# A change to a kernel

A Trainium2 kernel in raw Bass. Each change is traced through the code before it is run; then its result is given, and at the end why.

## The inputs

From the reference program:

~~~python
D_MODEL = 1024
BATCH = 1
SEQ = 512
DEPTH = 1
HEAD_DIM = 64
ATT_WIDTH = D_MODEL // 2
RWKV_WIDTH = D_MODEL - ATT_WIDTH
ATT_HEADS = ATT_WIDTH // HEAD_DIM
RWKV_HEADS = RWKV_WIDTH // HEAD_DIM
MIX_WIDTH = ATT_WIDTH + RWKV_WIDTH
DILATED_PATTERNS = ((128, 1), (512, 4), (2048, 16))
DECAY_LORA = 64
AAA_LORA = 64
GATE_LORA = 128
SHIFT_WIDTH = 3 * RWKV_WIDTH + DECAY_LORA + AAA_LORA + GATE_LORA
IN_WIDTH = 3 * ATT_WIDTH + SHIFT_WIDTH
PEER_N_KEYS = 128
PEER_N_EXPERTS = PEER_N_KEYS * PEER_N_KEYS
PEER_HEADS = 8
PEER_KEY_DIM = 256
PEER_TOPK = 16
PEER_TOKEN_BLOCK = 128
NORM_EPS = 1e-6
LNX_EPS = 64e-5
MASK_VALUE = -1e30
RET_W = 3 * D_MODEL // 8
RET_HEADS = RET_W // HEAD_DIM
HGRN_W = 3 * D_MODEL // 8
HGRN_HEADS = HGRN_W // HEAD_DIM
HGRN_DK = HEAD_DIM
GLA_W = D_MODEL // 4
GLA_HEADS = GLA_W // HEAD_DIM
GLA_DK = HEAD_DIM // 2
GLA_QK = GLA_HEADS * GLA_DK
GLA_GATE_RANK = 16
GLA_TAU = 16.0
D_MIX = RET_W + HGRN_W + GLA_W
CHUNK = 64
ROPE_BASE = 10000.0
def setup_inputs(seed=0):
    out = dict(first_inputs(seed))
    for name, value in second_inputs(seed + 1).items():
        if name != "x":
            out[name + "_2"] = value
    return out
def setup_inputs(seed=0):
    import zlib
    import numpy as np
    out = dict(_drawn_inputs(seed))
    spreads = {}
    factors = {'norm1_g': 4.017,
     'q_norm_g': 8.0,
     'k_norm_g': 8.0,
     'w_decay_up': 6.894,
     'k_k': 3.93,
     'k_a': 3.237,
     'lnx_g': 8.0,
     'lnx_b': 8.0,
     'norm2_g': 8.0,
     'peer_w_query': 3.061,
     'peer_sub_keys1': 3.006,
     'peer_sub_keys2': 3.229,
     'peer_u': 3.38,
     'peer_v': 3.004,
     'norm_mix_2': 5.812,
     'norm_ffn_2': 6.405,
     'ret_norm_2': 8.0,
     'hgrn_norm_2': 8.0,
     'gla_ba_2': 8.0,
     'gla_norm_2': 8.0,
     'router_group_b_2': 8.0,
     'router_expert_b_2': 34.868,
     'norm_final_2': 8.861}
    for name, (base, spread) in spreads.items():
        noise = np.random.default_rng([zlib.crc32(name.encode()), seed]).standard_normal(out[name].shape)
        drawn = base * np.exp(spread * noise) if base else spread * noise
        out[name] = jnp.asarray(drawn.astype(out[name].dtype))
    for name, factor in factors.items():
        out[name] = (out[name] * factor).astype(out[name].dtype)
    return out
~~~

## The kernel

This version passes the check below. Parts that the changes do not touch are left out, as marked.

~~~python
from contextlib import ExitStack
import math
import numpy as np
import concourse.bass as bass
from concourse import mybir
ALU = mybir.AluOpType
ACT = mybir.ActivationFunctionType
AX = mybir.AxisListType
F32 = mybir.dt.float32
F32R = mybir.dt.float32r
I32 = mybir.dt.int32
U32 = mybir.dt.uint32
P = 128
S = 512
TT = S // P
D = 1024
KD = D // P
# ... lines 18 to 24 left out
MOE_EXTRA = 16
MOE_PAIRS = (N_EXPERTS + MOE_EXTRA) // 2
MOE_PLAIN = N_EXPERTS - MOE_EXTRA
# ... lines 28 to 45 left out
RC = 64
# ... lines 47 to 100 left out
class Core:
    def __init__(self, nc, dram, ctx):
        self.nc, self.dram, self.ctx = nc, dram, ctx
        self.names = {}
        self.retired, self.cleared = [], []
        self.bank = [ctx.enter_context(nc.psum_tensor(f"bank{i}", [P, S], F32)) for i in range(8)]
# ... lines 107 to 110 left out
    def sems(self, ctx, *names):
        held = ExitStack()
        found = []
        for name in names:
            n = self.names[name] = self.names.get(name, 0) + 1
            found.append(held.enter_context(self.nc.semaphore(name if n == 1 else f"{name}_{n}")))
        ctx.callback(self.retire, found, held)
        return found if len(found) > 1 else found[0]
# ... lines 119 to 149 left out
RING = 3
class WeightRing:
    def __init__(self, core, items):
        self.core, self.items, self.issued = core, items, 0
        self.memory = ExitStack()
        self.slots = core.sb("weight_slots", [P, RING, KD * S], ctx=self.memory, side="right")
        self.loaded = [core.ctx.enter_context(core.nc.semaphore(f"weight_loaded{i}")) for i in range(RING)]
        self.used = core.ctx.enter_context(core.nc.semaphore("weight_used"))
    def view(self, i):
        n = self.items[i].shape[1]
        return self.slots[:, i % RING, 0:KD * n].rearrange("p (k n) -> p k n", k=KD)
# ... lines 161 to 170 stand in the diff
    return ap.unsqueeze(2).to_broadcast([ap.shape[0], ap.shape[1], n])
def tiled(ap, n):
    return ap.unsqueeze(1).to_broadcast([ap.shape[0], n, ap.shape[1]])
def allocate(core):
    nc = core.nc
    core.x = core.sb("x", [P, KD, S])
    core.vec = core.sb("vec", [P, NVEC])
    core.ident = core.sb("ident", [P, P])
    core.ones = core.sb("ones", [P, P])
    core.headones = core.sb("headones", [P, P])
    core.mod = core.sb("mod", [P, 12 * KD])
    core.gain = core.sb("gain", [P, 4 * KD])
    core.root = core.sb("root", [P, S])
    core.h_rows = nc.dram_tensor("h_rows_kept", (S, D), F32, kind="Internal").ap()
    core.x_kept = nc.dram_tensor("x_kept", (P, KD * S), F32, kind="Internal").ap()
    core.cond_kept = nc.dram_tensor("cond_kept", (1, D), F32, kind="Internal").ap()
    core.answered = nc.dram_tensor("answered", (2 * S, D), F32, kind="Internal").ap()
# ... lines 188 to 196 left out
class Modulation:
    FIRST, NEEDED, QUARTERS = 28, 16, 64
    def __init__(self, core, st):
        self.core, self.at, self.conds = core, {}, [None, core.sb("cond_2", [P, D], ctx=st)[:, :]]
        self.dotted, self.added = core.sems(st, "mod_dotted", "mod_added")
        self.parts_added, self.next = 0, 0
    def lend(self, st, first, last, slots):
        loaded = [self.core.sems(st, f"mod_loaded{i}") for i in range(len(slots))]
# ... lines 205 to 207 left out
    def load(self, sp, n):
        to, loaded, _, other = self.at[n]
        if other is not None:
            sp.wait_ge(self.dotted, 2 * (other + 1))
        sp.dma_start(to, self.core.dram["ada_rows"][n, :, :]).then_inc(loaded, 16)
# ... lines 213 to 219 left out
    def dot(self, dve, q):
        n, f = divmod(q, 2)
        rows, loaded, count, _ = self.at[n]
# ... lines 223 to 225 left out
        dve.scalar_tensor_tensor(out=row, in0=row, scalar=1.0, in1=self.conds[q // 48], op0=ALU.mult, op1=ALU.mult,
                                 accum_out=self.core.mod[:, q:q + 1]).then_inc(self.dotted, 1)
    def finish(self, dve, lo, hi, norms):
        core = self.core
        dve.wait_ge(self.dotted, hi)
        at = VEC_AT["ada_b"][0]
        dve.tensor_tensor(core.mod[:, lo:hi], core.mod[:, lo:hi], core.vec[:, at + lo:at + hi], ALU.add).then_inc(self.added, 1)
        self.parts_added += 1
        dve.wait_ge(self.added, self.parts_added)
        for j in norms:
            scale = 48 * (j // 2) + 24 * (j % 2) + 8
            g = ("norm1_g", "norm2_g", "norm_mix_2", "norm_ffn_2")[j]
            dve.scalar_tensor_tensor(out=core.gain[:, j * KD:(j + 1) * KD], in0=core.mod[:, scale:scale + KD], scalar=1.0,
                                     in1=core.col(g, 0, KD), op0=ALU.add, op1=ALU.mult).then_inc(self.added, 1)
# ... lines 240 to 252 stand in the diff
    def begin(self, sp, scaled):
        sp.wait_ge(self.kept, 16)
        sp.wait_ge(scaled, KD)
        sp.dma_start(self.cond, self.core.cond_kept.rearrange("a n -> (a n)").partition_broadcast(P)).then_inc(self.cond_loaded, 16)
    def load(self, sp, upto):
        for j in range(self.issued, min(upto, self.LAST - self.FIRST)):
            n, f = divmod(self.FIRST + j, 2)
            if j >= self.PLACES:
# ... lines 261 to 268 stand in the diff
        if c not in self.AT:
            return
        j = self.made
# ... lines 272 to 277 left out
        dve.scalar_tensor_tensor(out=row, in0=row, scalar=1.0, in1=self.cond, op0=ALU.mult, op1=ALU.mult,
                                 accum_out=self.core.mod[:, q:q + 1]).then_inc(self.dotted, 1)
    def finish(self, dve):
        core, lo, hi = self.core, self.FIRST, self.LAST
        at = VEC_AT["ada_b"][0]
        dve.wait_ge(self.dotted, hi - lo)
        dve.tensor_tensor(core.mod[:, lo:hi], core.mod[:, lo:hi], core.vec[:, at + lo:at + hi], ALU.add).then_inc(self.added, 1)
# ... lines 285 to 287 left out
def stage_first(core, zr, qk, v, h, m, bias, bias_loaded):
    nc, ring, x, bank = core.nc, core.ring, core.x, core.bank
# ... lines 290 to 303 left out
    gain, shift, rms = core.gain[:, 0:8], core.mod[:, 0:8], core.root
    with ExitStack() as st:
        r_hi, r_lo = [core.sb(n, [P, KD, S], F32R, ctx=st) for n in ("rhs_hi", "rhs_lo")]
# ... lines 307 to 321 left out
        r_upper, r_split, w_upper, w_split, chunk_used, bank_full = core.sems(
# ... lines 323 to 327 left out
        with nc.Block() as block:
# ... lines 329 to 405 left out
            def _(act):
# ... lines 407 to 413 left out
                def upper(c):
# ... lines 415 to 474 left out
            def _(dve):
# ... lines 476 to 481 left out
                def lower(c):
# ... lines 483 to 487 left out
                def shift_over(i):
                    _, at, tiles = PLAN[i]
                    for f in range(tiles):
                        u, ps = at + f, tile_bank(i, f)
# ... lines 492 to 556 left out
def stage_project(core, first, plan, rhs, only_dve=False, norm=None, root=None, router=None, ahead=None, later=None, rest=None):
    nc, ring = core.nc, core.ring
    items = tiles_of(core, first, plan)
# ... lines 560 to 565 left out
    with ExitStack() as st:
        r_hi, r_lo = [core.sb(n, [P, KD, S], F32R, ctx=st) for n in ("rhs_hi", "rhs_lo")]
        w_hi, w_lo = [core.sb(n, [P, CH, S], F32R, ctx=st) for n in ("w_hi", "w_lo")]
        r_upper, r_split, w_upper, w_split, chunk_used, act_emptied, dve_emptied = core.sems(
            st, "r_upper", "r_split", "w_upper", "w_split", "chunk_used", "act_emptied", "dve_emptied")
        low_summed, high_summed = core.sems(st, "low_rows_summed", "high_rows_summed")
        bank_full, scaled, shifted, squared, summed, logged = core.sems(st, "bank_full", "norm_scaled", "shifted", "squared", "norm_summed", "logged")
# ... lines 573 to 575 left out
        def evacuate(eng, i, mine, emptied):
            if i < len(items) - 1:
                eng.wait_ge(chunk_used, (i + 1) * KD)
            for f, rows, width, evac in items[i][1]:
                if mine(f):
                    if i == len(items) - 1:
                        eng.wait_ge(bank_full, f + 1)
                    evac(eng, core.bank[i % 2 * BANKS + f][0:rows, 0:width], f).then_inc(emptied, 1)
# ... lines 584 to 590 left out
        with nc.Block() as block:
            @block.sync
            def _(sp):
                core.clear_used(sp)
                if ahead is not None:
                    ahead.load(sp)
                    ring.load(sp, first + RING)
                    rest.keep_x(sp)
                    sp.wait_ge(r_split, KD)
                    ahead.load_restart(sp)
                if rest is not None:
# ... lines 602 to 609 stand in the diff
                if router is not None:
                    router.load(sp)
            @block.scalar
            def _(act):
                def upper(i, k):
                    c, w = i * KD + k, ring.view(first + i)
# ... lines 616 to 619 left out
                    act.activation(w_hi[:, c % CH, 0:w.shape[2]], w[:, k, :], ACT.Copy).then_inc(w_upper, 1)
                def row(k):
                    if norm is not None:
                        act.wait_ge(scaled, k + 1)
                        act.activation(rhs[:, k, :], rhs[:, k, :], ACT.Identity, bias=norm[1][:, k:k + 1]).then_inc(shifted, 1)
                        act.wait_ge(shifted, k + 1)
                    act.activation(r_hi[:, k, :], rhs[:, k, :], ACT.Copy).then_inc(r_upper, 1)
                def split(i, k):
# ... lines 628 to 642 left out
                if root is not None:
                    act.wait_ge(r_split, KD)
# ... lines 645 to 652 left out
                if router is not None:
                    act.wait_ge(r_split, KD)
# ... lines 655 to 659 left out
            def _(dve):
                def lower(i, k):
# ... lines 662 to 665 left out
                def row_lower(k):
                    dve.wait_ge(r_upper, k + 1)
                    dve.tensor_tensor(r_lo[:, k, :], rhs[:, k, :], r_hi[:, k, :].bitcast(F32), ALU.subtract).then_inc(r_split, 1)
                def split(i, k):
# ... lines 670 to 687 left out
                if root is not None:
                    for to, of in ((4, 5), (6, 7)):
                        dve.wait_ge(squared, of + 1)
                        dve.tensor_tensor(rhs[:, to, :], rhs[:, to, :], rhs[:, of, :], ALU.add).then_inc(high_summed, 1)
# ... lines 692 to 696 left out
            def _(pool):
                if root is not None:
                    pool.wait_ge(squared, 4)
                    for to, of in ((0, 1), (2, 3)):
                        pool.tensor_tensor(rhs[:, to, :], rhs[:, to, :], rhs[:, of, :], ALU.add).then_inc(low_summed, 1)
                    pool.wait_ge(low_summed, 2)
# ... lines 703 to 708 stand in the diff
            @block.tensor
            def _(pe):
                for i, (kind, tiles) in enumerate(items):
# ... lines 712 to 715 left out
                    for k in range(KD):
                        c = i * KD + k
                        if i == 0:
                            pe.wait_ge(r_split, k + 1)
                        pe.wait_ge(w_split, c + 1)
                        if k == KD - 1:
                            pe.sem_inc(ring.used, 1)
# ... lines 723 to 752 left out
def attention_bias(core, st):
    lent = core.ring.slots[:, 1:3, :].rearrange("p r n -> p (r n)")
    return ([lent[:, j * TT * S:(j + 1) * TT * S].rearrange("p (i t) -> p i t", i=TT) for j in range(BIASES)],
            core.sems(st, *[f"bias_loaded{j}" for j in range(BIASES)]))
def stage_attention(core, qk, v, att, m, bias, bias_loaded):
    nc, bank = core.nc, core.bank
# ... lines 759 to 762 left out
    with ExitStack() as st:
# ... lines 764 to 768 left out
        scored, biased, topped, raised, turned, copied, mixed, inverse, scaled, out_turned, stored, cond_kept = core.sems(
# ... lines 770 to 772 left out
        turn_bank = lambda u: bank[4 + u % 2]
        with nc.Block() as block:
# ... lines 775 to 859 left out
            def _(act):
                def copy_turned(u):
# ... lines 862 to 864 left out
                    act.activation(probT[:, u % 2, :, :], turn_bank(u)[:, :].rearrange("p (j t) -> p j t", j=TT), ACT.Copy).then_inc(copied, 1)
                def store(p):
                    act.wait_ge(out_turned, p + 1)
                    act.activation(att[:, p, :], bank[7][:, :], ACT.Copy).then_inc(stored, 1)
# ... lines 869 to 878 left out
def inputs_to_dram(inputs):
# ... lines 880 to 886 left out
    rows = lambda name: a[name][0]
    dram = {"vec": np.concatenate(cols, 1), "xT": a["x"][0].T, "positions": a["positions_2"]}
# ... lines 889 to 893 left out
        dram[name] = rows(src)
# ... lines 895 to 906 left out
    return {k: np.ascontiguousarray(v) for k, v in dram.items()}
def build(nc, dram, out):
    with ExitStack() as ctx:
        core = Core(nc, dram, ctx)
        cuts = lambda w, widths: [w[:, sum(widths[:i]):sum(widths[:i + 1])] for i in range(len(widths))]
        IN1 = [512, 512, 512, 512, 512, 512, 256]
# ... lines 913 to 922 stand in the diff
        first_block(core, 0, mixed)
        second_block(core, 13, mixed, out)
        core.give_back()
def first_block(core, first, mixed):
# ... lines 927 to 949 left out
def stage_rwkv_scan(core, zr, sig, a, kk, sel, restart, mixed, m):
    nc, bank = core.nc, core.bank
    R, K, V = 0, 4, 8
    ROUNDS, NC, NL = 8, S // RC, len(RLEVELS)
# ... lines 954 to 958 left out
    with ExitStack() as st:
# ... lines 960 to 966 left out
        lent = core.ring.slots[:, :, :].rearrange("p r (j t) -> p (r j) t", t=S)
        own = [work[:, i, :] for i in range(21)]
        lent = [lent[:, i, :] for i in range(8 * RING)]
# ... lines 970 to 973 left out
        ahat, y0, u_sb, states, gain = own[14:19]
# ... lines 975 to 1033 left out
        with nc.Block() as block:
# ... lines 1035 to 1057 left out
            def _(dve):
# ... lines 1059 to 1092 left out
                def gram(n, g):
# ... lines 1094 to 1100 left out
                    else:
                        to = (ka, m_rb[n % 2], m_rk[n % 2])[g - 2]
                        dve.tensor_tensor(units(to), out, tiled(mask_of(n, 0 if g == 2 else 1), 2 * TT), ALU.mult).then_inc(gram_out, 1)
                def level(n, l, h):
# ... lines 1105 to 1109 left out
                    to = columns(off[n % 2][l][:, h * 4 * RC:(h + 1) * 4 * RC], m, early).rearrange("p (i b) w -> p i b w", i=TT)
                    ps = compact(z_bank[h][:, 0:2 * RC], m).rearrange("p (i b) w -> p i b w", i=TT)
# ... lines 1112 to 1157 left out
                def norm(f):
# ... lines 1159 to 1207 left out
                for n in range(ROUNDS):
                    ahead = n + 1 < ROUNDS
# ... lines 1210 to 1617 left out
def stage_residual(core, first, src, gate, router=None, later=None):
    x = core.x
    def evac(half):
        def f(eng, psum, t):
            k = 4 * half + t
            return eng.scalar_tensor_tensor(out=x[:, k, :], in0=psum, scalar=gate[:, k:k + 1], in1=x[:, k, :],
                                            op0=ALU.mult, op1=ALU.add)
        return f
    stage_project(core, first, [("T", [evac(0)] * 4), ("T", [evac(1)] * 4)], src, only_dve=True, root=core.root if router is None else None, router=router, later=later)
# ... lines 1627 to 1635 left out
        self.rest = scratch[:, 0, 2 * N_KEYS:4 * N_KEYS].rearrange("p (a n) -> p a n", a=2)
# ... lines 1637 to 1748 left out
def stage_peer(core, first, mixed):
    nc, bank, x, ring = core.nc, core.bank, core.x, core.ring
    h2 = mixed
    DEPTH, AHEAD = 8, 2
    OWN, LENT = 7, 2
# ... lines 1754 to 1758 left out
    gain, shift = core.gain[:, 8:16], core.mod[:, 24:32]
# ... lines 1760 to 1764 left out
    LAST = 116
# ... lines 1766 to 1771 left out
    earlier = {n: mine[i - 1] if i else None for mine in users for i, n in enumerate(mine)}
    landed = {n: 16 * (i + 1) for mine in users for i, n in enumerate(mine)}
    with ExitStack() as st:
# ... lines 1775 to 1786 left out
        lent = ring.slots[:, (first + 2) % RING, :].rearrange("p (j d) -> p j d", j=LENT)
        rows = [own[:, j, :] for j in range(OWN)] + [lent[:, j, :] for j in range(LENT)]
        arrived = [core.ctx.enter_context(nc.semaphore(f"rows_arrived{j}")) for j in range(OWN + LENT)]
# ... lines 1790 to 1809 left out
        def shaped(u):
            kind = units[u][0]
            ps = unit_bank(u)
# ... lines 1813 to 2058 left out
def second_block(core, first, mixed, out):
    nc = core.nc
    with ExitStack() as st:
        zg = core.sb("zg", [P, 14, S], ctx=st)
        v = core.sb("v2", [P, TT, D], ctx=st)
        zt = core.sb("zt", [P, 9, S], ctx=st)
# ... lines 2065 to 2078 stand in the diff
class MixerAhead:
    HUGE = 2.0 ** 60
    TURN = 2.0 * math.pi
    C1 = 6.28125
# ... lines 2083 to 2092 stand in the diff
        self.logs = core.sb("log_decay", [P, 4, S], ctx=st)
        self.cos, self.sin = [core.sb(name, [P, S], ctx=st)[:, :] for name in ("cos", "sin")]
        self.lb = core.sb("lower_bound", [P, 3, 3], ctx=st)
        self.freq = core.sb("inv_freq", [P, 1], ctx=st)
        self.wa2 = core.sb("wa2", [16, P], ctx=st)
        self.low, self.u, self.turns, self.rot, self.restart = mixed[:, 0:3, :], mixed[:, 3:6, :], mixed[:, 5, :], mixed[:, 6, 0:P], mixed[:, 7, :]
        self.turned = [mixed[:, i, :] for i in range(6)]
        self.keys = zg[:, 3:6, :]
        (self.angles_loaded, self.wa_loaded, self.rot_loaded, self.restart_loaded, self.step_sem, self.lb_shift, self.lb_raised, self.sig_done, self.floored,
         self.u_full, self.u_biased, self.u_abs, self.u_logged, self.q_raised, self.reduced, self.turned_angle, self.logged, self.low_logged,
         self.sine_done, self.cosine_done, self.rot_full, self.rot_added) = core.sems(
# ... lines 2104 to 2106 left out
    def load(self, sp):
        dram = self.core.dram
        sp.dma_start(self.sin.bitcast(I32), dram["positions"].rearrange("a t -> (a t)").partition_broadcast(P)).then_inc(self.angles_loaded, 16)
        sp.dma_start(self.freq[:, :], dram["inv_freq"]).then_inc(self.angles_loaded, 16)
        sp.dma_start(self.wa2[:, :], dram["wa2"]).then_inc(self.wa_loaded, 16)
# ... lines 2112 to 2119 left out
    def on_scalar(self, act, c, emptied_by):
        core, zg, keys, logs, low, u = self.core, self.zg, self.keys, self.logs, self.low, self.u
# ... lines 2122 to 2134 left out
        if 29 <= c < 32:
            if c == 29:
                emptied_by(act, self.QUERIES)
            act.activation(zg[:, c - 29, :], zg[:, c - 29, :], ACT.Silu).then_inc(self.q_raised, 1)
# ... lines 2139 to 2154 left out
    def on_vector(self, dve, c, r_split, emptied_by):
        core, zg, zt, keys, logs, low, u, lb = self.core, self.zg, self.zt, self.keys, self.logs, self.low, self.u, self.lb
# ... lines 2157 to 2190 left out
        if 22 <= c < 25:
# ... lines 2192 to 2196 left out
            dve.sem_inc(self.floored, 1)
# ... lines 2198 to 2218 left out
        if 48 <= c < 51 or 54 <= c < 57:
            i = c - 48 if c < 51 else c - 51
            if i % 3 == 0:
                dve.wait_ge(self.turned_angle, 2)
                emptied_by(dve, self.ROT_QUERIES if i == 0 else self.ROT_KEYS)
            dve.tensor_tensor(self.turned[i], zt[:, i, :], sin, ALU.mult).then_inc(self.sine_done, 1)
        for i in range(6):
            if c == self.ROT_ADD[i]:
# ... lines 2227 to 2233 stand in the diff
        pool.wait_ge(self.turned_angle, 2)
        for i in range(6):
            pool.wait_ge(self.sine_done, i + 1)
            pool.tensor_tensor(self.zt[:, i, :], self.zt[:, i, :], self.cos, ALU.mult).then_inc(self.cosine_done, 1)
    def on_tensor(self, pe, c, act_emptied, n_act):
        bank = self.core.bank
        if c == 22:
            pe.wait_ge(self.wa_loaded, 16)
            pe.wait_ge(act_emptied, sum(n_act[:self.LOW_RANK + 1]))
            pe.matmul(bank[self.U_BANK][:, :], self.wa2[:, :], self.zg[0:16, 13, :], start=True, stop=True).then_inc(self.u_full, 1)
        if c == 48:
            pe.wait_ge(self.u_biased, 1)
        for i in range(6):
            if c == self.ROT_AT[i]:
                pe.wait_ge(self.sine_done, i + 1)
# ... lines 2249 to 2264 stand in the diff
        ret_total = core.sb("ret_total", [P, 3, NC], ctx=st)
        logs, restart = ahead.logs, ahead.restart
        vh = core.sb("v_heads", [P, 8, NC, HD], ctx=st)
        more = core.sb("mix_work", [P, 12, S], ctx=st)
        place = [lent[:, i * S:(i + 1) * S] for i in range(8)] + [more[:, i, :] for i in range(12)] + [core.root[:, :]]
# ... lines 2270 to 2274 left out
        keys = zg[:, 3:6, :]
        sq = [zg[:, 0, :], zg[:, 1, :], zg[:, 2, :], zg[:, 9, :], zg[:, 10, :], zg[:, 3, :], zg[:, 4, :], zg[:, 5, :]]
        ROWS = [3, 4, 5, 6, 7, 0, 1, 2]
        gates = [zg[:, 6, :], zg[:, 7, :], zg[:, 8, :], zg[:, 11, :], zg[:, 12, :], zt[:, 6, :], zt[:, 7, :], zt[:, 8, :]]
        GAINS = [("hgrn_norm_2", 0), ("hgrn_norm_2", 1), ("hgrn_norm_2", 2), ("gla_norm_2", 0), ("gla_norm_2", 1),
# ... lines 2280 to 2290 stand in the diff
        SCORES = 7 * GATED + 14
        def score_no(g, j, n=0):
            return 7 * g + j if g < GATED else 7 * GATED + 2 * j + n if g == GLA else SCORES + g - RET
        def rows_to(g):
            return g if g <= GLA else g + 1
        score_of = lambda g, n=0: score[(g + n) % 2]
        v_of = lambda g, n=0: vh[:, 3 + g + n if g <= GLA else g - RET, :, :].rearrange("p c d -> p (c d)")
# ... lines 2298 to 2302 left out
        Y_BANKS = lambda g, n: bank[5] if n else bank[7]
# ... lines 2304 to 2307 left out
        with nc.Block() as block:
            @block.sync
            def _(sp):
                core.clear_used(sp)
                def heads_of_v(first, last, sem):
                    for h in range(2):
                        for p in range(2):
                            src = v[half_rows(p), :, :].rearrange("p i (f h d) -> p i f h d", h=2, d=HD)[:, :, first:last, h, :]
                            dst = vh[half_rows(h), first:last, :, :].rearrange("q f (i p) d -> q i f p d", p=2)[:, :, :, p, :]
                            for i in range(TT):
                                sp.dma_start(dst[:, i, :, :], src[:, i, :, :]).then_inc(sem, 16)
                sp.dma_start(picks[:, :, :], core.dram["mix_picks"]).then_inc(picks_loaded, 16)
                heads_of_v(3, 8, v_first)
                sp.dma_start(within[:, :, :], core.dram["ret_within"]).then_inc(loaded, 16)
                sp.dma_start(query_decay[:, :, :], core.dram["ret_query"]).then_inc(loaded, 16)
# ... lines 2323 to 2328 stand in the diff
                sp.wait_ge(v_last, 256)
            @block.scalar
            def _(act):
                def exponents(g, l):
                    act.wait_ge(upper, NL * g + l + 1)
                    act.wait_ge(lower, NL * g + l + 1)
                    act.activation(dec[l % 3], dec[l % 3], ACT.Exp).then_inc(dec_raised, 1)
                def ends(g):
                    act.wait_ge(summed, 2 * g + 1)
                    if g >= 2:
                        act.wait_ge(stated, g - 1)
# ... lines 2340 to 2343 left out
                    act.activation(total[g % 2][:, :, 1:NC], tiled(cum[g % 2][:, 2 * RC - 1:S:RC], HD), ACT.Exp).then_inc(ends_raised, 1)
                def copy_keys(g):
                    for n in pairs(g):
                        width = NC * (32 if g == GLA else HD)
                        act.wait_ge(ke_turned, rows_to(g) + n + 1)
                        ps = bank[3 if g >= RET else 4 + n]
                        to = keN[g % 2]
                        act.activation(to[:, n * width:(n + 1) * width], ps[:, 0:width], ACT.Copy).then_inc(ke_copied, 1)
                def copy_rows(g):
                    for n in pairs(g):
                        j = rows_to(g) + n
# ... lines 2355 to 2374 stand in the diff
                for r in range(3):
                    spread = act.activation(by_column(dec[r]), tiled(ret_total[:, r, :], HD), ACT.Copy)
# ... lines 2377 to 2382 stand in the diff
                def logs_of(j):
                    act.wait_ge(rms_full, j + 1)
                    act.activation(sq[j], bank[SQUARE_BANKS[j]][:, :], ACT.Ln, scale=1.0 / HD, bias=1e-6).then_inc(rms_logged, 1)
                def roots_of(first, last):
                    for j in range(first, last):
# ... lines 2388 to 2409 left out
            def _(dve):
                def prepare(g):
                    source = logs[:, g, :]
                    if g >= 2:
                        dve.wait_ge(lower, NL * (g - 1))
                        dve.wait_ge(upper, NL * (g - 1))
                        dve.wait_ge(ends_raised, 3 * (g - 1))
                        dve.wait_ge(ke_turned, rows_to(g - 2) + 1)
                        dve.wait_ge(stated, g - 1)
# ... lines 2419 to 2461 left out
                def merge(g, j):
                    for n in pairs(g):
# ... lines 2464 to 2472 left out
                        else:
                            m = MIX_LEVELS[j - 1]
                            ps = bank[no % 4][:, 0:S // 2].rearrange("p (u b w) -> p u b w", u=NC, w=m)
                            to = columns(score_of(g, n), m, 1).rearrange("p (u b) w -> p u b w", u=NC)
# ... lines 2477 to 2531 left out
                for r in range(3):
# ... lines 2533 to 2535 left out
                    dve.tensor_tensor(units(qe[g % 2]), units(zt[:, r, :]), tiled(query_decay[:, r, :], NC), ALU.mult).then_inc(qe_ready, 1)
# ... lines 2537 to 2539 left out
                    if g == RET:
                        dve.wait_ge(y_full, rows_to(GLA) + 2)
# ... lines 2542 to 2553 left out
            def _(pe):
                def score_products(g, j):
# ... lines 2556 to 2560 left out
                    for n in pairs(g):
# ... lines 2562 to 2564 left out
                        to = bank[no % 4]
                        for c in range(NC):
                            for h in range(2):
                                r = quarter(2 * n + h) if g == GLA else half_rows(h)
                                k, q = chunk(keys_in, c, r), chunk(queries_in, c, r)
                                if j == 0:
                                    mm = pe.matmul(chunk(to, c, half_rows(h)), k, q, start=True, stop=True)
                                else:
# ... lines 2573 to 2579 stand in the diff
                        if 1 <= g < RET:
                            pe.wait_ge(ke_copied, g)
                        for c in range(NC):
                            for h in range(2):
                                if g == GLA:
                                    r = quarter(2 * n + h)
                                    mm = pe.matmul(to[half_rows(h), c * 32:c * 32 + 32], chunk(ke[g % 2], c, r), core.ident[r, r], start=True, stop=True)
# ... lines 2587 to 2590 left out
                def key_values(g):
                    pe.wait_ge(ke_copied, rows_to(g) + len(pairs(g)))
                    if g >= 1:
                        pe.wait_ge(stated, g)
                    pe.wait_ge(v_first if g < RET else v_last, 256)
                    for n in pairs(g):
                        for c in range(NC):
                            for h in range(2):
                                r = half_rows(h)
                                if g == GLA:
                                    k = keN[g % 2][r, n * 32 * NC + c * 32:n * 32 * NC + (c + 1) * 32]
                                    to = by_column(bank[6])[quarter(2 * n + h), :, c]
                                else:
                                    k, to = chunk(keN[g % 2], c, r), by_column(bank[6])[r, :, c]
                                mm = pe.matmul(to, k, chunk(v_of(g, n), c, r), start=True, stop=True)
                    mm.then_inc(kv_full, 1)
                def rows(g):
                    pe.wait_ge(stated, g + 1)
                    pe.wait_ge(qe_ready, g + 1)
                    pe.wait_ge(merged, SCORES + g - RET + 1 if g >= RET else score_no(g, NL, 1 if g == GLA else 0) + 1)
                    for n in pairs(g):
                        j = rows_to(g) + n
                        to = Y_BANKS(g, n)
                        if n == 0 and j >= 1:
                            pe.wait_ge(squared, j - (1 if g == RET else 0))
                        for c in range(NC):
                            for h in range(2):
                                r = half_rows(h)
                                pe.matmul(chunk(to, c, r), chunk(v_of(g, n), c, r), chunk(score_of(g, n), c, r), start=True, stop=c == 0)
                            for h in range(2):
                                if c >= 1:
                                    r = quarter(2 * n + h) if g == GLA else half_rows(h)
                                    mm = pe.matmul(chunk(to, c, half_rows(h)), by_column(states[g % 2])[r, :, c - 1], chunk(qe[g % 2], c, r), start=False, stop=True)
                        mm.then_inc(y_full, 1)
                def squares(j):
                    pe.wait_ge(squared, max(j, rows_to(RET) - 1) + 1)
# ... lines 2627 to 2631 left out
                def within_products(r):
                    for c in range(NC):
                        for h in range(2):
                            mm = pe.matmul(chunk(bank[r], c, half_rows(h)), chunk(zt[:, 3 + r, :], c, half_rows(h)), chunk(zt[:, r, :], c, half_rows(h)),
                                           start=True, stop=True)
                    mm.then_inc(scored, 1)
                for g in range(RET):
# ... lines 2639 to 2644 stand in the diff
                    key_values(g)
                pe.wait_ge(merged, SCORES)
                for r in range(3):
                    within_products(r)
                rows(GLA)
                turn_keys(RET)
# ... lines 2651 to 2656 left out
                pe.wait_ge(ke_copied, rows_to(RET + 1) + 1)
# ... lines 2658 to 2665 left out
class Router:
    def __init__(self, core):
        self.core = core
# ... lines 2669 to 2673 left out
        core = self.core
# ... lines 2675 to 2692 left out
        core = self.core
        self.gain, self.shift = gain, shift
# ... lines 2695 to 2703 left out
        self.earlier = core.sb("earlier", [P, P], ctx=st)
# ... lines 2705 to 2712 left out
    def load(self, sp):
        dram, loaded = self.core.dram, self.loaded
        sp.dma_start(self.w[:, :, :], dram["router_w"].rearrange("(k p) n -> p k n", p=P)).then_inc(loaded, 16)
        sp.dma_start(self.b[:, :], dram["router_b"].rearrange("a n -> (a n)").partition_broadcast(P)).then_inc(loaded, 16)
        sp.dma_start(self.iota[:, :], dram["iota16"]).then_inc(loaded, 16)
        sp.dma_start(self.earlier[:, :], dram["earlier"]).then_inc(loaded, 16)
        sp.dma_start(self.table[:, :], dram["dispatch"]).then_inc(loaded, 16)
        sp.dma_start(self.fold[:, :], dram["rw_eye"]).then_inc(loaded, 16)
        for m in range(MOE_FIRST):
            self.load_unit(sp, m, self.weights[:, m, :])
        sp.wait_ge(loaded, 96)
# ... lines 2724 to 2738 left out
        for to, of in ((0, 1), (2, 3)):
# ... lines 2740 to 2743 left out
        for n, (to, of) in enumerate(((4, 5), (6, 7))):
# ... lines 2745 to 2748 left out
    def score(self, pe, squares, x_ready, last):
        x, weighted, ones = self.core.x, self.weighted, self.sum_column
        lower, upper = self.score_bank[0:RC, :], self.score_bank[RC:P, :]
# ... lines 2752 to 2773 left out
def pair_order():
    plain, mixed = MOE_PLAIN // 2, MOE_EXTRA
    order = list(range(3))
    rest = iter(range(3, plain))
# ... lines 2778 to 2789 left out
def stage_experts(core, router, out, buf):
    nc, bank, T, N = core.nc, core.bank, MOE_T, MOE_PAIRS
    r = router
    iota, earlier, table = r.iota, r.earlier, r.table
# ... lines 2794 to 2800 left out
    def used(m):
        n, part = divmod(m, 2 * MOE_UNITS)
        return MOE_UNITS * n + part // 2 + 1
    with ExitStack() as st:
# ... lines 2805 to 2853 left out
        rows = r.weights[:, 0:TT, :].rearrange("p i (j d) -> p i j d", j=2)
# ... lines 2855 to 3244 left out
    dram = {k[3:]: nc.dram_tensor(k, a.shape, mybir.dt.from_np(a.dtype), kind="ExternalInput").ap() for k, a in arrays.items()}
# ... lines 3246 to 3249 left out
~~~

## The check

Each version is built for the chip and then run in the instruction-level simulator with its race detector on. The run must end, and the outputs must be finite and agree with the reference within bounds. A version can fail by a data race, a semaphore race, a deadlock, NaN or inf, wrong values, a read of memory that it has not written, or a refusal by the build. The simulator fills memory that was never written with NaN and refuses most reads of bytes that still belong to an earlier tile. The race detector takes semaphore waits and drains, with what follows from them, as order. Queue order serves between TensorE's matmuls and transposes, except in the row-tile case below; on another engine it does not order a compute instruction's write after an earlier compute instruction's read, whatever the distance. It also counts as data races, when nothing orders them, two engines on one PSUM bank and 32-partition quadrant, reads included; two matmuls from different row tiles of one tiling mode into one bank and quadrant; and two Pool instructions in which different Q7 cores both read or both write the same 16 partitions, the cores being counted from each operand's start partition. A wait on an engine's compute instruction covers its earlier compute instructions. Most reads of SBUF or PSUM bytes last written under another tensor's name are refused, padding included.

## Change 1, to the kernel above

~~~diff
--- before.py
+++ after.py
@@ -161,10 +161,12 @@
     def load(self, sp, upto):
         while self.issued < min(upto, len(self.items)):
             i = self.issued
+            self.issued += 1
+            if self.items[i] is None:
+                continue
             if i >= RING:
                 sp.wait_ge(self.used, i - RING + 1)
             sp.dma_start(self.view(i), self.items[i].rearrange("(k p) n -> p k n", p=P)).then_inc(self.loaded[i % RING], 16)
-            self.issued += 1
     def arrived(self, pe, i):
         pe.wait_ge(self.loaded[i % RING], 16 * (i // RING + 1))
 def repeat(ap, n):
@@ -240,13 +242,14 @@
             self.parts_added += 1
 class LaterModulation:
     FIRST, LAST, PLACES = 64, 96, 3
-    AT = list(range(14, 78, 2))
+    AT = [14 + 13 * j // 8 for j in range(32)]
     def __init__(self, core, st):
         self.core, self.made = core, 0
         flat_x = core.x[:, :, :].rearrange("p k t -> p (k t)")
         self.x, self.rows, self.cond = flat_x, [flat_x[:, i * D:i * D + D] for i in range(self.PLACES)], flat_x[:, self.PLACES * D:(self.PLACES + 1) * D]
         self.kept, self.back, self.cond_loaded, self.dotted, self.added = core.sems(st, "x_kept", "x_back", "cond_loaded", "later_dotted", "later_added")
         self.loaded = core.sems(st, *[f"later_loaded{i}" for i in range(self.PLACES)])
+        self.rejoined = core.sems(st, "rows_rejoined")
         self.issued = 0
     def keep_x(self, sp):
         sp.dma_start(self.core.x_kept, self.x).then_inc(self.kept, 16)
@@ -261,8 +264,12 @@
                 sp.wait_ge(self.dotted, j - self.PLACES + 1)
             sp.dma_start(self.rows[j % self.PLACES], self.core.dram["ada_rows"][n, :, f * D:f * D + D]).then_inc(self.loaded[j % self.PLACES], 16)
             self.issued = j + 1
+    def rejoin(self, pool, upper, lower, split):
+        pool.wait_ge(split, KD)
+        pool.wait_ge(self.dotted, self.LAST - self.FIRST)
+        for k in range(KD):
+            pool.tensor_tensor(self.core.x[:, k, :], upper[:, k, :].bitcast(F32), lower[:, k, :].bitcast(F32), ALU.add).then_inc(self.rejoined, 1)
     def return_x(self, sp):
-        sp.wait_ge(self.dotted, self.LAST - self.FIRST)
         sp.dma_start(self.x, self.core.x_kept).then_inc(self.back, 16)
         sp.wait_ge(self.back, 16)
     def dots(self, dve, c):
@@ -602,8 +609,7 @@
                     rest.begin(sp, scaled)
                     for i in range(len(plan)):
                         ring.load(sp, first + RING + i + 1)
-                        rest.load(sp, 4 * i + 4)
-                    rest.return_x(sp)
+                        rest.load(sp, 5 * i + 5)
                 ring.load(sp, first + len(plan) + RING)
                 if ahead is not None:
                     ahead.all_loaded(sp)
@@ -703,6 +709,8 @@
                     pool.tensor_tensor(rhs[:, 0, :], rhs[:, 0, :], rhs[:, 2, :], ALU.add).then_inc(low_summed, 1)
                 if ahead is not None:
                     ahead.on_pool(pool)
+                if rest is not None:
+                    rest.rejoin(pool, r_hi, r_lo, r_split)
                 if router is not None:
                     router.clear_columns(pool)
                     router.sum_rows(pool, rhs, squared)
@@ -913,10 +921,10 @@
         IN1_ORDER = [0, 1, 6, 3, 4, 5, 2]
         in1 = cuts(dram["w_in"], IN1)
         IN2 = [384] * 8 + [256, 256, 272]
-        IN2_ORDER = [5, 10, 4, 2, 0, 1, 6, 9, 8, 3, 7]
+        IN2_ORDER = [5, 10, 4, 2, 0, 1, 6, 8, 9, 3, 7]
         in2 = cuts(dram["w_in2"], IN2)
         core.ring = WeightRing(core, [in1[i] for i in IN1_ORDER] + cuts(dram["w_out"], [512] * 2)
-                               + cuts(dram["w_query"], [512] * 4) + [in2[i] for i in IN2_ORDER]
+                               + cuts(dram["w_query"], [512] * 4) + [in2[i] for i in IN2_ORDER] + [None]
                                + cuts(dram["w_out2"], [512] * 2))
         allocate(core)
         mixed = core.sb("mixed", [P, KD, S])
@@ -2065,14 +2073,16 @@
         into = lambda z, at, n: ("T", [copy_to(lambda f: z[:, at + f, :])] * n)
         rows = lambda at, n: ("N", copy_to(lambda t: v[:, t, at:at + n]))
         plan = [into(zg, 3, 3), ("T", [copy_to(lambda f: zg[:, 11 + f, :])] * 2 + [copy_to(lambda f: zg[0:16, 13, :])]), into(zg, 0, 3),
-                rows(0, 384), into(zt, 0, 3), into(zt, 3, 3), rows(384, 384), rows(768, 256), into(zg, 9, 2), into(zt, 6, 3), into(zg, 6, 3)]
+                rows(0, 384), into(zt, 0, 3), into(zt, 3, 3), rows(384, 384), into(zg, 9, 2), rows(768, 256)]
+        gate_tiles = [zt[:, 6 + f, :] for f in range(3)] + [zg[:, 6 + f, :] for f in range(3)]
+        rest = LaterModulation(core, st)
         ahead = MixerAhead(core, st, zt, zg, mixed)
-        stage_project(core, first, plan, mixed, norm=(core.gain[:, 16:24], core.mod[:, 48:56]), ahead=ahead, rest=LaterModulation(core, st))
-        stage_mixer(core, zt, zg, v, mixed, core.ring.slots[:, (first + len(plan) - 1) % RING, :], ahead)
+        stage_project(core, first, plan, mixed, norm=(core.gain[:, 16:24], core.mod[:, 48:56]), ahead=ahead, rest=rest)
+        stage_mixer(core, zt, zg, v, mixed, core.ring.slots[:, (first + len(plan) - 1) % RING, :], ahead, first + len(plan), gate_tiles, rest)
     with ExitStack() as st:
         router = Router(core)
         router.allocate(st, core.gain[:, 24:32], core.mod[:, 72:80])
-        stage_residual(core, first + 11, mixed, core.mod[:, 64:72], router)
+        stage_residual(core, first + 12, mixed, core.mod[:, 64:72], router)
         core.ring.memory.close()
         router.experts_semaphores()
         stage_experts(core, router, out, mixed)
@@ -2083,10 +2093,10 @@
     C2 = 0.0019350051879882812
     C3 = TURN - C1 - C2
     MAGIC = 12582912.0
-    KEYS, LOW_RANK, QUERIES, ROT_QUERIES, ROT_KEYS, GLA_QUERIES = 0, 1, 2, 4, 5, 8
-    ROT_AT = [64, 65, 68, 69, 72, 78]
-    ROT_BANK = [2, 3, 2, 3, 7, 7]
-    ROT_ADD = [69, 70, 73, 74, 77, 83]
+    KEYS, LOW_RANK, QUERIES, ROT_QUERIES, ROT_KEYS, GLA_QUERIES = 0, 1, 2, 4, 5, 7
+    ROT_AT = [57, 58, 61, 62, 65, 66]
+    ROT_BANK = [6, 7, 6, 7, 6, 7]
+    ROT_ADD = [62, 63, 66, 67, 70, 71]
     U_BANK = 3
     def __init__(self, core, st, zt, zg, mixed):
         self.core, self.zt, self.zg = core, zt, zg
@@ -2227,7 +2237,7 @@
                 dve.wait_ge(self.rot_full, i + 1)
                 dve.wait_ge(self.cosine_done, i + 1)
                 dve.tensor_tensor(zt[:, i, :], core.bank[self.ROT_BANK[i]][:, :], zt[:, i, :], ALU.add).then_inc(self.rot_added, 1)
-        if c == 79:
+        if c == 71:
             emptied_by(dve, self.GLA_QUERIES)
             step(dve.tensor_scalar(zg[:, 9, :], zg[:, 9, :], 32 ** -0.5, None, ALU.mult))
     def on_pool(self, pool):
@@ -2249,16 +2259,21 @@
                 if i == 0:
                     pe.wait_ge(self.rot_loaded, 16)
                 if i >= 2:
-                    pe.wait_ge(self.rot_added, i - 1 if i < 5 else 5)
+                    pe.wait_ge(self.rot_added, i - 1)
                 pe.matmul(bank[self.ROT_BANK[i]][:, :], self.rot[:, :], self.turned[i], start=True, stop=True).then_inc(self.rot_full, 1)
-        if c == 80:
-            pe.wait_ge(self.rot_added, 4)
 def flat(ap):
     return ap.rearrange("p a t -> p (a t)")
-def stage_mixer(core, zt, zg, v, mixed, lent, ahead):
+def stage_mixer(core, zt, zg, v, mixed, lent, ahead, first, gate_tiles, rest):
     nc, bank = core.nc, core.bank
     NC, NL = S // RC, len(MIX_LEVELS)
     GATED, GLA, RET, UNITS = 3, 3, 4, 7
+    ring = core.ring
+    GATE_BANK, GATES, WIDTH, ITEM = bank[5], 2 * len(gate_tiles), S // 2, len(gate_tiles)
+    gate_begin = lambda g, j: min(4 * 7 * g + 4 * j if g < GLA else 4 * 7 * GLA + 2 * j, GATES * KD)
+    gate_steps = lambda g, j: range(gate_begin(g, j), gate_begin(g, j + 1))
+    last_slot = {n // KD: 7 * g + j for g in range(RET) for j in range(7) for n in gate_steps(g, j)}
+    gate_half = lambda u: slice(u % 2 * WIDTH, u % 2 * WIDTH + WIDTH)
+    assert len(last_slot) == GATES and gate_begin(GLA, 7) == GATES * KD
     with ExitStack() as st:
         picks = core.sb("mix_picks", [P, 1 + NL, RC], U32, ctx=st)
         within, query_decay, key_decay = [core.sb(name, [P, 3, RC], ctx=st) for name in ("ret_within", "ret_query", "ret_key")]
@@ -2280,11 +2295,11 @@
                  ("ret_norm_2", 0), ("ret_norm_2", 1), ("ret_norm_2", 2)]
         (loaded, v_first, v_last, zeroed, gates_raised, summed, upper, lower, dec_raised, ends_raised, q_ready, k_ready, qe_ready, ke_ready,
          scored, merged, ke_turned, ke_copied, kv_full, stated, y_full, y_copied, squared, rms_full, rms_logged, rms_raised, scaled, gated,
-         totals_spread, picks_loaded) = core.sems(
+         totals_spread, picks_loaded, gate_full, gate_copied) = core.sems(
             st, "mix_loaded", "v_first", "v_last", "mix_zeroed", "gates_raised", "mix_summed", "upper_halves", "lower_halves",
             "dec_raised", "ends_raised", "q_ready", "k_ready", "qe_ready", "ke_ready", "scored", "merged", "ke_turned", "ke_copied", "kv_full",
             "stated", "mix_y_full", "mix_y_copied", "mix_squared", "rms_full", "rms_logged", "rms_raised", "mix_scaled", "mix_gated",
-            "totals_spread", "picks_loaded")
+            "totals_spread", "picks_loaded", "gate_full", "gate_copied")
         q_of = lambda g: zg[:, g, :] if g < GATED else zg[:, 9, :]
         k_of = lambda g: keys[:, g, :] if g < GATED else zg[:, 10, :]
         pairs = lambda g: range(2) if g == GLA else range(1)
@@ -2323,6 +2338,9 @@
                 sp.dma_start(key_decay[:, :, :], core.dram["ret_key"]).then_inc(loaded, 16)
                 sp.dma_start(ret_total[:, :, :], core.dram["ret_total"]).then_inc(loaded, 16)
                 heads_of_v(0, 3, v_last)
+                ring.load(sp, first + 5)
+                sp.wait_ge(gate_full, GATES)
+                rest.return_x(sp)
                 sp.wait_ge(picks_loaded, 16)
                 sp.wait_ge(loaded, 64)
                 sp.wait_ge(v_first, 256)
@@ -2355,20 +2373,30 @@
                         act.wait_ge(y_full, j + 1)
                         act.activation(mixed[:, ROWS[j], :], Y_BANKS(g, n)[:, :], ACT.Copy).then_inc(y_copied, 1)
                         act.activation(sq[j], Y_BANKS(g, n)[:, :], ACT.Square).then_inc(squared, 1)
+                def copy_gates(after, upto):
+                    for u in range(GATES):
+                        if after < last_slot[u] <= upto:
+                            act.wait_ge(gate_full, u + 1)
+                            if u % ITEM == ITEM - 1:
+                                act.sem_inc(ring.used, 1)
+                            act.activation(gate_tiles[u // 2][:, gate_half(u)], GATE_BANK[:, gate_half(u)], ACT.Copy).then_inc(gate_copied, 1)
                 for l in range(3):
                     exponents(0, l)
                 for g in range(RET):
                     ends(g)
                     for l in range(3, NL):
                         exponents(g, l)
+                    copy_gates(7 * g - 1, 7 * g + 1)
                     if g >= 1:
                         copy_rows(g - 1)
                     if g + 1 < RET:
                         exponents(g + 1, 0)
                         exponents(g + 1, 1)
+                    copy_gates(7 * g + 1, 7 * g + 5)
                     copy_keys(g)
                     if g + 1 < RET:
                         exponents(g + 1, 2)
+                    copy_gates(7 * g + 5, 7 * g + 6)
                 act.wait_ge(q_ready, NL * RET)
                 act.wait_ge(k_ready, NL * RET)
                 act.wait_ge(loaded, 64)
@@ -2377,6 +2405,7 @@
                 spread.then_inc(totals_spread, 1)
                 copy_rows(GLA)
                 copy_keys(RET)
+                act.wait_ge(gate_copied, GATES)
                 act.activation(zg[:, 6:9, :], zg[:, 6:9, :], ACT.Silu).then_inc(gates_raised, 1)
                 act.activation(zg[:, 11:13, :], zg[:, 11:13, :], ACT.Silu).then_inc(gates_raised, 1)
                 act.activation(zt[:, 6:9, :], zt[:, 6:9, :], ACT.Silu).then_inc(gates_raised, 1)
@@ -2573,7 +2602,23 @@
                                     out = to[half_rows(h), c * RC // 2:(c + 1) * RC // 2].rearrange("p (b w) -> p b w", w=m)
                                     mm = pe.matmul(out, k, columns(q, m, 1), start=True, stop=True)
                         mm.then_inc(scored, 1)
+                def gate_products(g, j):
+                    for n in gate_steps(g, j):
+                        u, k = divmod(n, KD)
+                        if k == 0 and u % ITEM == 0:
+                            ring.arrived(pe, first + u // ITEM)
+                        if k == 0 and u >= 2:
+                            pe.wait_ge(gate_copied, u - 1)
+                        if u == 0:
+                            pe.wait_ge(rest.rejoined, k + 1)
+                        f = u // 2 % 3
+                        mm = pe.matmul(GATE_BANK[:, gate_half(u)], ring.view(first + u // ITEM)[:, k, f * P:f * P + P], core.x[:, k, gate_half(u)],
+                                       start=k == 0, stop=k == KD - 1)
+                        if k == KD - 1:
+                            mm.then_inc(gate_full, 1)
                 def turn_keys(g):
+                    if g == GLA:
+                        pe.wait_ge(gate_copied, GATES)
                     pe.wait_ge(ke_ready, g + 1)
                     for n in pairs(g):
                         to = bank[3 if g >= RET else 4 + n]
@@ -2639,6 +2684,7 @@
                     after = 1 if g == GLA else 3
                     for j in range(NL + 1):
                         score_products(g, j)
+                        gate_products(g, j)
                         if g >= 1 and j == after:
                             rows(g - 1)
                     turn_keys(g)
~~~

### Trace

1. Hunks in order.
- `WeightRing.load`: advances `issued` first and skips `None` items.
- `LaterModulation`: new `AT`, new semaphore `rejoined`, new Pool `rejoin` writing `core.x` from r_hi + r_lo; `return_x` loses its wait on `dotted`.
- `stage_project`: `rest.load(5*i+5)`, `return_x` removed, Pool calls `rejoin`.
- `build`: IN2_ORDER swaps 9 and 8, and `None` is added before w_out2.
- `second_block`: plan of 9 items, `gate_tiles`, residual at first+12.
- `MixerAhead`: GLA_QUERIES 7, ROT_AT, ROT_BANK and ROT_ADD moved, c == 71, and the c == 80 wait removed.
- `stage_mixer`: `gate_products` on PE into bank 5, `copy_gates` on ACT, semaphores `gate_full` and `gate_copied`, and SP's `ring.load(first + 5)` and `return_x`.

2. Ring numbering. The second block starts at item 13. The plan covers 13..21, the gates are 22 and 23, `None` is 24, and w_out2 is 25 and 26. The residual's first + 12 = 25 agrees. Slots: lent is 21 % 3 = 0, gates use 1 and 2, w_out2 uses 1 and 2. Does the skip break `arrived`? Item 25 needs loaded[1] >= 16 * 9, from items 1, 4, ..., 25, which is nine loads. Item 26 likewise has nine on slot 2. Slot 0 has no later item. The counts close.

3. `ring.used`. PE brings it to 22 with item 21. ACT adds one at u = 5 and one at u = 11, giving 23 and 24. SP's load of 25 waits for 23 and that of 26 for 24. Each increment follows `act.wait_ge(gate_full, u + 1)`, so the slot's reading matmuls have completed. Closed.

4. LaterModulation timing. AT is 14, 15, 17, 18, 20, 22, 23, ..., with the last 14 + 403 // 8 = 64, under 72 chunks, all distinct. SP at i = 0 loads item 16 (needs chunk 7), then rows j = 0..4, the last needing dotted 2 (c = 15). At i = 3, item 19 needs used 17 (c = 31) and row 19 needs dotted 17 (AT[16] = 40). Item 20 is issued after that and is first used at c = 56. At i = 6, item 22 is followed by row 31, needing dotted 29 (AT[28] = 59), ahead of its use at 64. No cycle is visible.

5. `rejoin`. Pool waits r_split 8. DVE's r_split comes after `dve.wait_ge(r_upper, k + 1)`, so r_hi is ordered too. It also waits dotted 32, after which rows and cond in x are no longer read. The operands are SBUF and fp32 by bitcast, so Pool is legal. `kept` was waited in `begin`, so x is already in DRAM. PE waits `rest.rejoined, k + 1` in its first group. `return_x` follows `sp.wait_ge(gate_full, GATES)`, which covers all reads of core.x. Closed.

6. Rotations. Item 7 (c 56..63) has two tiles; with the usual four banks per parity it takes banks 4 and 5, and item 8 takes 0..3, leaving 6 and 7 for rotations. The value of BANKS and the lines at PE's item start are left out. ROT_AT[2] = 61 waits rot_added 1, added at DVE c = 62, a lead of one as in 68 against 69. ROT_AT[5] = 66 waits 4, added at 67. rot_full trails by five chunks, as before. GLA scaling at 71 is seven past 64, matching 79 against 72. ROT_ADD's last value 71 is the last chunk. No fault shows in printed lines.

7. Gate indices. NL + 1 is 7 by the assert's use of slots 0..6. gate_begin(0, j) = 4j, (1, j) = 28 + 4j, (2, j) = 56 + 4j, and for g = 3 it is 84 + 2j capped at 96, so 12 groups of 8 steps. Group u = 0 is n 0..7, last slot 1; u = 1 is n 8..15, slot 3; u = 2 is n 16..23, slot 5; u = 3 is n 24..31, starting in slot 6. Each output is [128, 256] fp32, half of one 2 KiB bank. Tile u // 2 and item u // 6 agree with order 3, 7.

8. Accumulation bits in bank 5. start=True for u = 1 clears the bits of the whole bank. Group u = 0 has already ended by PE order and its data stays, as the Trainium skill's PSUM page says that first_mm clears bits only. Values close.

9. Bank 5 against other users. Scores use banks no % 4, keys of g < 3 use bank 4, kv uses 6, and Y for n = 0 uses 7. `turn_keys(GLA)` uses 4 and 5 and first waits `gate_copied, GATES`. Y with n = 1 comes later still. Closed.

10. Bank 5 between PE and ACT. The copy reads `GATE_BANK[:, gate_half(u)]`; the matmuls of u + 1 write the other half of the same bank, all 128 partitions. Does a wait separate them? In `gate_products`, PE's only wait on copies is `if k == 0 and u >= 2: pe.wait_ge(gate_copied, u - 1)`. For u = 3 that is 2, meaning copies 0 and 1 are done; copy 2 is not covered. ACT's copy 2 waits `gate_full, 3`, meaning groups 0..2; group 3 is not covered. Disjoint halves do not help, since the check counts two engines on one bank and quadrant, and the skill's PSUM page says disjoint columns of one bank still collide.

11. Can order come another way? In g = 0, ACT calls `copy_gates(1, 5)`, which takes u = 1 and u = 2 back to back. Between copy 1 and copy 2 lies only the wait on gate_full 3. PE starts u = 3 in slot 6 after `score_products(0, 6)`. Whatever level data that needs comes from exponents of g = 0, all issued on ACT before any gate copy, so it does not imply copy 2. In the other direction, group 3 itself waits for copy 1, so nothing ACT waited on before copy 1 can already include group 3; the wait added after it is gate_full 3 only, and group 3 reports as 4. Both orders stay open. The same shape recurs: group 1 has no copy wait at all, and copy 0 waits only for gate_full 1.

12. Remaining: the SiLU reads zg 6:9 and zt 6:9 after `act.wait_ge(gate_copied, GATES)`. This closes, and no deadlock is seen: the last groups are copied in copy_gates calls of g = 3. With gate_begin(3, 6) = 96, u = 11 has last slot 7 * 3 + 5 = 26, inside `copy_gates(22, 26)`, which precedes `copy_keys(GLA)` on ACT. PE can therefore pass the wait in `turn_keys(GLA)`.

13. Weighing: weights, numbering, x reuse and waits are sound in the printed lines. The half-bank double buffer leaves ACT's read of bank 5 unordered with PE's next group, in the same quadrants, proven for copy 2 against group 3. The forecast is a PSUM bank conflict reported as a data race.

Verdict before the run: it fails with a data race (chance of passing: 6 in 100).

### Result

The version failed with a data race.

~~~text
PsumBankConflict: PSUM bank conflict (core 0): Activation READ(bank5) and the earlier PE WRITE(bank5) both use PSUM bank 5, partitions 0-31, and nothing orders them: the earlier instruction is PE instruction #7409 and engine Activation is only synchronized with PE instructions through #7389.
Prior Instruction I-24816 :  PE Matmult out=[dt.float32@bank5_set+256:[[512, 128], [1, 256]]] in=[dt.float32@x_set+1792:[[4096, 128], [1, 256]], dt.float32@weight_slots_set+5248:[[12288, 128], [1, 128]]] start_tensor_calc=False stop_tensor_calc=False tile_size=(128, 128) tile_position=(0, 0) 
Current Instruction I-24019 : ACT Activation wait:S[gate_full]>=1 out=[dt.float32@zt_set+3072:[[4608, 128], [1, 256]]] in=[dt.float32@bank5_set:[[512, 128], [1, 256]], 0, 1, 0] func=ActivationFunctionType.Copy  update:S[gate_copied]++1
~~~

## Trying a fix

Steps 10 and 11 found it: Activation's `gate_full>=1` copy 0 reads bank5 while PE #7409, group u = 1 at k = 3 (`x_set+1792`), writes `bank5_set+256`. Groups need alternate banks; waiting every copy deadlocks u = 5 against `copy_rows(0)`. Keys move to bank 6, freeing bank 4.

~~~diff
--- before.py
+++ after.py
@@ -2269,5 +2269,5 @@
     GATED, GLA, RET, UNITS = 3, 3, 4, 7
     ring = core.ring
-    GATE_BANK, GATES, WIDTH, ITEM = bank[5], 2 * len(gate_tiles), S // 2, len(gate_tiles)
+    GATE_BANKS, GATES, WIDTH, ITEM = bank[4:6], 2 * len(gate_tiles), S // 2, len(gate_tiles)
     gate_begin = lambda g, j: min(4 * 7 * g + 4 * j if g < GLA else 4 * 7 * GLA + 2 * j, GATES * KD)
     gate_steps = lambda g, j: range(gate_begin(g, j), gate_begin(g, j + 1))
@@ -2365,5 +2365,5 @@
                         width = NC * (32 if g == GLA else HD)
                         act.wait_ge(ke_turned, rows_to(g) + n + 1)
-                        ps = bank[3 if g >= RET else 4 + n]
+                        ps = bank[3 if g >= RET else 6 - n]
                         to = keN[g % 2]
                         act.activation(to[:, n * width:(n + 1) * width], ps[:, 0:width], ACT.Copy).then_inc(ke_copied, 1)
@@ -2380,5 +2380,5 @@
                             if u % ITEM == ITEM - 1:
                                 act.sem_inc(ring.used, 1)
-                            act.activation(gate_tiles[u // 2][:, gate_half(u)], GATE_BANK[:, gate_half(u)], ACT.Copy).then_inc(gate_copied, 1)
+                            act.activation(gate_tiles[u // 2][:, gate_half(u)], GATE_BANKS[u % 2][:, gate_half(u)], ACT.Copy).then_inc(gate_copied, 1)
                 for l in range(3):
                     exponents(0, l)
@@ -2613,5 +2613,5 @@
                             pe.wait_ge(rest.rejoined, k + 1)
                         f = u // 2 % 3
-                        mm = pe.matmul(GATE_BANK[:, gate_half(u)], ring.view(first + u // ITEM)[:, k, f * P:f * P + P], core.x[:, k, gate_half(u)],
+                        mm = pe.matmul(GATE_BANKS[u % 2][:, gate_half(u)], ring.view(first + u // ITEM)[:, k, f * P:f * P + P], core.x[:, k, gate_half(u)],
                                        start=k == 0, stop=k == KD - 1)
                         if k == KD - 1:
@@ -2622,5 +2622,5 @@
                     pe.wait_ge(ke_ready, g + 1)
                     for n in pairs(g):
-                        to = bank[3 if g >= RET else 4 + n]
+                        to = bank[3 if g >= RET else 6 - n]
                         if 1 <= g < RET:
                             pe.wait_ge(ke_copied, g)
~~~

Group u now shares a bank only with u - 2, whose copy its existing wait covers. In bank 6, `rows(g - 1)` already waited `stated` g before `turn_keys(g)`, and `key_values(g)` waits for the key copies, so no new wait or cycle arises. The risks are a left-out user of bank 4 or 6 and a second fault in the stretch that the stop hid, such as the new exponent order. Passing seems more likely than not. Chance of passing: 72 in 100.

The patched version passed the check.

The run bears out alternating the banks while keeping the half-width groups; the patched version was not run on a chip. It cures the fault, adds no wait and gives up no part of the change. No run tested the bank 6 hunk alone, and its argument rests on left-out lines: those in which the Vector engine reads bank 6 and raises `stated`, and those that could name another user of bank 4 or 6. "Group u now shares a bank only with u - 2" is false: all groups of one parity share a bank, and bank 5 also takes GLA's n = 1 keys and Y.

## Why change 1 failed

The rule, from the check, is that two engines on one bank and quadrant need order, whatever the columns. Before the change `stage_project` made these tiles: successive items alternated between sets of banks through `i % 2 * BANKS + f`, and each evacuation waited for `chunk_used` or `bank_full`.

A chip would be harmed where the accesses overlap: the Trainium skill's PSUM page reports a measured collision error for a TensorE write against a ScalarE read in one bank and quadrant, disjoint columns included. That was not run for this kernel.

The trace in hindsight. The forecast of the trace was right, and step 10 decided it: "the matmuls of u + 1 write the other half of the same bank". The run named the pair in step 11's closing sentence; its lead example, copy 2 against group 3, is the same fault met later. Step 6 rested on left-out lines ("the usual four banks"), and step 11's claim about level data rested on left-out waits in `score_products`. The patched version leaves the lines of steps 2 to 6 alone, with `ITEM` and `GATES` unchanged, so its pass supports them in simulation, the `ring.used` increments at u = 5 and 11 included. It also supports step 12's finding of no deadlock, since it leaves every wait and increment as it was.

To carry over. When two accumulation groups take halves of one PSUM bank as a double buffer between TensorE and another engine, check that something orders the next group's writes against the previous group's copy. Disjoint columns in the same quadrants give no protection. Where nothing orders the two, put successive groups in different banks, and order each reuse of a bank after the last copy out of it.
